# A change to a kernel

A Trainium2 kernel in Tile. Each change is traced through the code before it is run; then its result is given, and at the end why.

## The inputs

From the reference program:

~~~python
D_MODEL = 2048
BATCH = 1
SEQ = 512
DEPTH = 1
D_MIX = D_MODEL
D_FF = 4 * D_MODEL
CONV_W = 4
CHUNK = 64
EPS = 1e-6
ROPE_BASE = 10000.0
RWKV_LN_EPS = 64e-5
GDN_HEADS = 4
GDN_DK = D_MIX // 16
GDN_DV = D_MIX // 16
GDN_QK = GDN_HEADS * GDN_DK
GDN_V = GDN_HEADS * GDN_DV
GDN_PW = 2 * GDN_QK + 2 * GDN_V + 2 * GDN_HEADS
RET_HEADS = 4
RET_DV = D_MIX // 16
RET_DK = RET_DV // 2
RET_QK = RET_HEADS * RET_DK
RET_V = RET_HEADS * RET_DV
RET_PW = 2 * RET_QK + 2 * RET_V
M2_HEADS = 8
M2_HEADDIM = D_MIX // 32
M2_GROUPS = 2
M2_STATE = 128
M2_W = M2_HEADS * M2_HEADDIM
M2_BC = M2_GROUPS * M2_STATE
M2_PW = 2 * M2_W + 2 * M2_BC + M2_HEADS
RW_HEADS = 8
RW_N = D_MIX // 32
RW_W = RW_HEADS * RW_N
RW_W_LORA = 32
RW_A_LORA = 32
RW_G_LORA = 96
RW_PW = 3 * RW_W + RW_W_LORA + RW_A_LORA + RW_G_LORA
P_TOTAL = GDN_PW + RET_PW + M2_PW + RW_PW
kernel_name = 'hybrid_parallel_heads_block'
_first_inputs = setup_inputs
_narrow_inputs = setup_inputs
~~~

The reference program's inputs, by name, type and shape:

~~~text
x: float32 [1, 512, 2048]
norm1_w: float32 [1, 2048]
w_in: float32 [1, 2048, 6832]
gdn_conv_w: float32 [1, 4, 1536]
gdn_a_log: float32 [1, 4]
gdn_dt_bias: float32 [1, 4]
gdn_norm_w: float32 [1, 128]
ret_norm_w: float32 [1, 512]
m2_conv_w: float32 [1, 4, 1024]
m2_conv_b: float32 [1, 1024]
m2_a_log: float32 [1, 8]
m2_dt_bias: float32 [1, 8]
m2_d: float32 [1, 8]
m2_norm_w: float32 [1, 512]
rw_mu: float32 [1, 1696]
rw_w0: float32 [1, 512]
rw_w_up: float32 [1, 32, 512]
rw_a0: float32 [1, 512]
rw_a_up: float32 [1, 32, 512]
rw_g_up: float32 [1, 96, 512]
rw_k_k: float32 [1, 512]
rw_k_a: float32 [1, 512]
rw_r_k: float32 [1, 8, 64]
rw_ln_w: float32 [1, 512]
rw_ln_b: float32 [1, 512]
w_out: float32 [1, 2048, 2048]
norm2_w: float32 [1, 2048]
w_ffn_up: float32 [1, 2048, 8192]
w_ffn_down: float32 [1, 8192, 2048]
final_norm_w: float32 [2048]
~~~

## The kernel

This version passes the check below. Parts that the changes do not touch are left out, as marked.

~~~python
import math
from contextlib import ExitStack
import numpy as np
import concourse.bass as bass
import concourse.tile as tile
from concourse import mybir
from concourse._compat import with_exitstack
F32 = mybir.dt.float32
F32R = mybir.dt.float32r
AF = mybir.ActivationFunctionType
ALU = mybir.AluOpType
AX = mybir.AxisListType
PSUM = bass.MemoryType.PSUM
T = 512
D = 2048
DFF = 8192
EPS = 1e-6
RW_EPS = 64e-5
DECAY_C = 0.5 * math.exp(-0.5)
GDN0, RET0, M20, RW0 = 0, 2056, 3592, 5136
ORDER = [("D", 0), ("A", 0), ("D", 1), ("A", 1), ("C", 0), ("D", 2), ("A", 2), ("C", 1), ("D", 3), ("A", 3),
         ("B", 0), ("B", 1)]
QUANTUM = 4
def _blocks():
# ... lines 25 to 27 left out
    for kind, j in ORDER:
# ... lines 29 to 32 left out
        elif kind == "C":
            out += [r(M20 + 1024 + 128 * j), r(M20 + 1280 + 128 * j)]
            out += [r(M20 + o + 256 * j) for o in (512, 640, 0, 128)]
        else:
            out += [r(RET0 + 128 * j), r(RET0 + 256 + 128 * j)]
            out += [r(RET0 + o + 256 * j) for o in (512, 640, 1024, 1152)]
    return out
BLOCKS = _blocks()
NBLK = len(BLOCKS)
_P = {}
# ... lines 43 to 48 left out
NPAR = _np
_C = {}
# ... lines 51 to 57 left out
NCON = _nc
_L = ["reset", "dmask", "cos", "sin"]
def _consts():
    c = np.zeros((128, NCON), np.float32)
    wide = np.zeros((4, 128, 512), np.float32)
    def put(n, a):
        if n in _L:
            wide[_L.index(n)] = a
            return
        o, w = _C[n]
        c[:, o:o + w] = np.broadcast_to(a, (128, w)) if np.ndim(a) < 2 else a
    p = np.arange(128)
    i, j = p[:, None], p[None, :]
# ... lines 71 to 82 left out
    def level(r, n, b):
        cc = np.arange(n)[None, :]
        return (r // (2 * b) == cc // (2 * b)) & (r % (2 * b) >= b) & (cc % (2 * b) < b)
# ... lines 86 to 104 left out
    def put(n, a, k=0):
        o, _ = _P[n]
        a = np.asarray(a)
        if a.ndim == 1:
            a = a[:, None]
        c[:a.shape[0], o + k:o + k + a.shape[1]] = a
# ... lines 111 to 125 left out
def _arrays(x):
# ... lines 127 to 129 left out
    for b, cols in enumerate(BLOCKS):
        part = w[:, :, cols].reshape(2, 8, 128, len(cols)).transpose(0, 2, 1, 3)
        if len(cols) == 128:
            win[b] = part
        else:
            win[b].reshape(2, 128, 1024)[:, :, :8 * len(cols)] = part.reshape(2, 128, -1)
    wout = x["w_out"][0].reshape(8, 2, 128, 4, 512).transpose(3, 0, 2, 1, 4)
    wup = x["w_ffn_up"][0].reshape(2, 8, 128, 64, 128).transpose(3, 0, 2, 1, 4)
    wdn = x["w_ffn_down"][0].reshape(32, 2, 128, 4, 512).transpose(0, 3, 2, 1, 4)
    lora = np.zeros((128, 1024), np.float32)
    lora[:96, :512] = x["rw_g_up"][0]
    lora[96:, :512] = x["rw_a_up"][0]
    lora[:32, 512:] = x["rw_w_up"][0]
    c = np.ascontiguousarray
    return {
        "x": c(x["x"][0]),
        "norms": c(np.stack([x["norm1_w"][0], x["norm2_w"][0], x["final_norm_w"]])),
        "win": c(win.reshape(NBLK, 2, 128, 1024)),
        "wout": c(wout.reshape(4, 8, 128, 1024)),
        "wup": c(wup.reshape(64, 2, 128, 1024)),
        "wdn": c(wdn.reshape(32, 4, 128, 1024)),
        "lora": lora,
        "params": _params(x),
        "consts": _consts()[0],
        "wide": _consts()[1],
    }
class Ctx:
    pass
@with_exitstack
def tile_trunk(ctx: ExitStack, tc: tile.TileContext, ins, out):
    nc = tc.nc
    V, A, PE, G = nc.vector, nc.scalar, nc.tensor, nc.gpsimd
    pool = lambda name, bufs, **kw: ctx.enter_context(tc.tile_pool(name=name, bufs=bufs, **kw))
    cp = pool("c", 1)
    pa = pool("a", 8)
    pw = pool("w", 3)
    pd = pool("d", 1, space=bass.MemoryType.DRAM)
    mix = ExitStack()
    c2 = mix.enter_context(tc.tile_pool(name="c2", bufs=1))
    ps = mix.enter_context(tc.tile_pool(name="s", bufs=1))
    pp = pool("pp", 2, space=PSUM)
    pm = pool("pm", 6, space=PSUM)
    NS, NM = 26, 6
    S = lambda n="s", dt=F32: ps.tile([128, 512], dt, tag="s", name=n, bufs=NS)
    M = lambda n="m": ps.tile([128, 1024], F32, tag="m", name=n, bufs=NM)
    BK = lambda n="bk": pm.tile([128, 512], F32, tag="bk", name=n)
    small = lambda n, w: ps.tile([128, w], F32, tag=f"q{w}", name=n, bufs=6)
    E128 = lambda n: ps.tile([128, 128], F32, tag="e", name=n, bufs=8)
    E8 = lambda n: E128(n).rearrange("p (c j) -> p c j", c=8)
    def keep_o(m, o):
        o_tiles[m] = pd.tile([128, 512], F32, tag=f"o{m}", name=f"o{m}")
        nc.sync.dma_start(o_tiles[m], o)
    ident = cp.tile([128, 128], F32, name="ident")
    con = c2.tile([128, NCON], F32, name="con")
    par = c2.tile([128, NPAR], F32, name="par")
    wide = {}
    def C(n, a=0, w=None):
        if n in _L:
            if n not in wide:
                wide[n] = S(n)
                nc.scalar.dma_start(wide[n], ins["wide"][_L.index(n)])
            return wide[n][:, a:a + (w or 512)]
        return con[:, _C[n][0] + a:_C[n][0] + a + (w or _C[n][1])]
    Pm = lambda n, a=0, w=1: par[:, _P[n][0] + a:_P[n][0] + a + w]
    def bc(ap, shape):
        return ap.broadcast_to(shape)
    def hidden(p):
        return 8 * (p // 4) + p % 4, 8 * (p // 4) + 4 + p % 4
    EARLY = 4
    hq = [pd.tile([128, 8, 4, 256], F32, tag=f"h1_{c}", name=f"h1_{c}") for c in range(8)]
    e11 = [pd.tile([128, 256], F32, tag=f"e{p}", name=f"e{p}") for p in range(EARLY)]
    seq = [(ins["win"][b, q], 8 * len(BLOCKS[b])) for b in range(NBLK) for q in range(2)]
    seq += [(ins["wout"][n, q], 1024) for n in range(4) for q in (6, 7, 0, 1)]
    seq += 2 * [(ins["wout"][n, q], 1024) for n in range(4) for q in (4, 5, 2, 3)]
    seq += [(ins["wup"][hidden(p)[0], q], 1024) for p in range(EARLY) for q in range(2)]
    raws, halves = {}, {}
    st = {"l": 0, "s": 0, "n": 0}
    def halves_of(i, w):
        if 2 <= i < 4:
            return S("wh", F32R), S("wl", F32R)
        return new_halves()
    homes = {"hi": [(pw, 3)], "lo": [(pw, 3)], "raw": [(pw, 3)]}
    at = {t: -1 for t in homes}
    def rotating(tag, dt):
        at[tag] = i = (at[tag] + 1) % sum(n for _, n in homes[tag])
        for p, n in homes[tag]:
            if i < n:
                return p.tile([128, 1024], dt, tag=tag, name=tag, bufs=n)
            i -= n
    def new_halves():
        return [rotating(t, F32R) for t in ("hi", "lo")]
    def new_raw():
        return rotating("raw", F32)
    def ahead(more=0, by=V, splits=True):
        while True:
            if splits and st["s"] < min(st["l"], st["n"] + 2 + more):
                r, w = raws.pop(st["s"])
                h, l = halves_of(st["s"], w)
                A.copy(h[:, :w], r[:, :w])
                by.tensor_tensor(l[:, :w], r[:, :w], h[:, :w].bitcast(F32), op=ALU.subtract)
                halves[st["s"]] = (h, l)
                st["s"] += 1
            elif st["l"] < min(len(seq), st["n"] + 4 + more):
                ap, w = seq[st["l"]]
                r = new_raw()
                nc.sync.dma_start(r[:, :w], ap[:, :w])
                raws[st["l"]] = (r, w)
                st["l"] += 1
            else:
                return
    def wd(c, i, j, s, q):
        return ins["wdn"][4 * c + 2 * i + q, 2 * j + s]
    sums = {}
    def add_weights():
        late = None
        for c in range(8):
            for s in range(2):
                for q in range(2):
                    for m, y in ((5, wd(c, 0, 0, s, q)), (7, wd(c, 1, 1, s, q))):
                        h = yield
                        pace = cp.tile([128, 2], F32, tag="pace", name="pace", bufs=8)
                        A.copy(pace[:, 0:1], h[:, 0:1].bitcast(F32))
                        G.tensor_tensor(pace[:, 1:2], pace[:, 0:1], mhalf[:, 0:1], op=ALU.mult)
                        d = sums[m, c, s, q] = pd.tile([128, 1024], F32, tag=f"t{m}{c}{s}{q}", name="t")
                        G.dma_start(d, wd(c, 0, 1, s, q))
                        if late:
                            G.dma_start(*late, accum_op=ALU.add, max_dma_last_dim=1024)
                        late = d, y
        yield
        G.dma_start(*late, accum_op=ALU.add, max_dma_last_dim=1024)
    adding = add_weights()
    next(adding)
    def add_one(h):
        try:
            adding.send(h)
        except StopIteration:
            pass
    def weights(more=0):
        ahead(more)
        w = halves.pop(st["n"])
        st["n"] += 1
        return w
    def split(dst_h, dst_l, src):
        A.copy(dst_h, src)
        V.tensor_tensor(dst_l, src, dst_h.bitcast(F32), op=ALU.subtract)
    mhalf = cp.tile([128, 16], F32, name="mhalf")
    phalf = cp.tile([128, 16], F32, name="phalf")
    G.memset(mhalf, -0.5)
    G.memset(phalf, 0.5)
    warm = small("warm", 2)
    A.activation(warm, mhalf[:, 0:2], AF.Tanh)
    EN = mybir.EngineType
    order = []
    def in_order(*engines):
        if order:
            order.pop().__exit__(None, None, None)
        if engines:
            order.append(tc.manual_schedule(engines=set(engines)))
            order[0].__enter__()
    in_order(EN.PE, EN.SP, EN.Activation, EN.DVE)
    xt = {}
    def load_x(t):
        xt[t] = [S(f"x{t}_{i}") for i in range(4)]
        for i in range(4):
            nc.sync.dma_start(xt[t][i], ins["x"][128 * t:128 * t + 128, 512 * i:512 * i + 512])
    load_x(0)
    nc.scalar.dma_start(ident, ins["consts"][:, 0:128])
# ... lines 297 to 300 left out
    def rsqrt(dst, src, n):
        G.tensor_tensor(dst, src, mhalf[:, :n], op=ALU.pow)
    def squares(ss, src, i):
        A.activation(S("junk"), src, AF.Square, accum_out=ss[:, i:i + 1])
    def mean_rsqrt(src, ss=None):
        s1 = small("s1", 2)
        if ss is None:
            ss = small("ss", 4)
            for i in range(4):
                squares(ss, src[i], i)
        V.tensor_reduce(s1[:, 0:1], ss, axis=AX.X, op=ALU.add)
        V.tensor_scalar(s1[:, 0:1], s1[:, 0:1], 1.0 / D, EPS, op0=ALU.mult, op1=ALU.add)
        rsqrt(s1[:, 1:2], s1[:, 0:1], 1)
        return s1[:, 1:2]
    def norm_i(src, rs, row, dst, i):
        V.scalar_tensor_tensor(dst[i], src[i], rs, row[i], op0=ALU.mult, op1=ALU.mult)
    def norm(src, rs, row, dst):
        for i in range(4):
            norm_i(src, rs, row, dst, i)
    def norm_T(xn, ah, al, t, chunks=range(4)):
        for i in chunks:
            bk = BK()
            for k in range(4):
                PE.transpose(bk[:, 128 * k:128 * k + 128], xn[i][:, 128 * k:128 * k + 128], ident)
            c = slice(128 * t, 128 * t + 128)
            split(ah[i][:, :, c], al[i][:, :, c], bk.rearrange("p (k t) -> p k t", k=4))
    AT = lambda n: pa.tile([128, 4, 512], F32R, tag="a", name=n)
    ahi = [AT(f"ah{i}") for i in range(4)]
    alo = [AT(f"al{i}") for i in range(4)]
    rs = [mean_rsqrt(xt[0])]
    norm(xt[0], rs[0], nrow, xt[0])
    rs.append(mean_rsqrt(xt[1]))
    ahead(-2, splits=False)
    load_x(2)
# ... lines 335 to 340 left out
    ahead(by=G)
    norm_T(xt[1], ahi, alo, 1, (2, 3))
    rs.append(mean_rsqrt(xt[2]))
    norm(xt[2], rs[2], nrow, xt[2])
    rs.append(mean_rsqrt(xt[3]))
    nc.sync.dma_start(par, ins["params"])
    ahead(2)
    nc.sync.dma_start(con[:, 128:], ins["consts"][:, 128:])
    lora = M("lora")
    nc.sync.dma_start(lora, ins["lora"])
    hb, omu, oka, hn, hmd = (c2.tile([128, w], F32, name=n) for n, w in
                             (("hb", 8), ("omu", 14), ("oka", 4), ("hn", 9), ("hmd", 8)))
    def derived():
        A.mul(hb[:, 0:4], Pm("w0", 0, 4), 0.5)
        A.mul(hb[:, 4:8], Pm("a0", 0, 4), 0.5)
        V.tensor_scalar(omu, Pm("mu0", 0, 14), -1.0, 1.0, op0=ALU.mult, op1=ALU.add)
        V.tensor_scalar(oka, Pm("ka", 0, 4), -1.0, 1.0, op0=ALU.mult, op1=ALU.add)
        A.mul(hn[:, 0:5], Pm("gnw", 0, 5), 0.5)
        A.mul(hmd, Pm("md", 0, 8), 0.5)
    blk = [0]
    def proj():
        w = len(BLOCKS[blk[0]])
        blk[0] += 1
        acc = pp.tile([128, 512], F32, tag="pp", name="acc")
        n = 0
        for q in range(2):
            h, l = weights()
            for k in range(8):
# ... lines 369 to 371 left out
                for a, b in ((wh, rh), (wh, rl), (wl, rh)):
                    PE.matmul(acc[:w], a, b, start=n == 0, stop=n == 47)
                    n += 1
                    if n % QUANTUM == 0 and n < 48:
                        yield "Q"
        ahead()
# ... lines 378 to 380 left out
    def lora_proj():
        wts = [halves.pop(i) for i in range(4)]
        st["n"] = 4
        accs = [pp.tile([128, 512], F32, tag="pp", name="acc") for _ in range(2)]
        for th in range(2):
            ts = slice(256 * th, 256 * th + 256)
            for b in range(2):
                w, n = len(BLOCKS[b]), 0
                for kk in range(16):
                    h, l = wts[2 * b + kk // 8]
# ... lines 391 to 393 left out
                    for x, y in ((wh, rh), (wh, rl), (wl, rh)):
                        PE.matmul(accs[b][:w, ts], x, y, start=n == 0, stop=n == 47)
                        n += 1
                for i in range(4) if th == 0 else ():
                    norm_T(xt[2 + b], ahi, alo, 2 + b, (i,))
                    if b == 0:
# ... lines 400 to 407 left out
    def shift(acc, mu, om, rows=slice(0, 128), dst=None):
        m = dst if dst is not None else S("mix")
        A.activation(m[rows], acc[rows], AF.Copy, scale=om[rows])
        V.scalar_tensor_tensor(m[rows, 1:512], acc[rows, 0:511], mu[rows], m[rows, 1:512], op0=ALU.mult, op1=ALU.add)
        return m
    keep = c2.tile([128, 4, 60], F32, name="keep")
    lx = {}
    def lora_blocks():
# ... lines 416 to 431 left out
        b3 = bk[:, 0:64].rearrange("p (c k) -> p c k", c=4)
        beta, dt, la = keep[:, :, 0:4], keep[:, :, 4:16], keep[:, :, 16:28]
        A.activation(beta, b3[:, :, 0:4], AF.Tanh, scale=0.5)
        V.tensor_scalar(beta, beta, 0.5, 0.5, op0=ALU.mult, op1=ALU.add)
        u = ps.tile([128, 6, 48], F32, tag="u6", name="u", bufs=1)
# ... lines 437 to 448 left out
        V.tensor_scalar(u[:, 5], u[:, 0], 0.0, None, op0=ALU.max)
        V.tensor_tensor(dt, v(4), v(5), op=ALU.add)
        ea = small("ea", 12)
        A.activation(ea, Pm("alog", 0, 12), AF.Exp)
        V.scalar_tensor_tensor(la, dt, -1.0, bc(ea.unsqueeze(1), (128, 4, 12)), op0=ALU.mult, op1=ALU.mult)
        lx["beta"], lx["dt"], lx["la"] = beta, dt, la
        yield 12
        lc = small("lc", 48)
# ... lines 457 to 460 left out
        ex = c2.tile([128, 3, 4, 12], F32, name="ex")
        A.activation(ex.rearrange("p a c k -> p (a c k)"), bk[:, 0:144], AF.Exp)
        lx["eg"], lx["etail"], lx["etot"] = ex[:, 0], ex[:, 1], ex[:, 2]
    def inverse_base(LT16, cnt):
        XT16 = E8("XT16")[:, :cnt]
        V.tensor_copy(XT16, bc(C("i16").unsqueeze(1), (128, cnt, 16)))
        for i in range(15, 0, -1):
            xi, tm = E8("xi")[:, :cnt], E8("xm")[:, :cnt]
            w = slice(i, 16)
            V.stream_shuffle(xi[:, :, w], XT16[:, :, w], [(p // 16) * 16 + i for p in range(32)])
            V.tensor_tensor(tm[:, :, w], xi[:, :, w], bc(LT16[:, :, i:i + 1], (128, cnt, 16 - i)), op=ALU.mult)
            V.tensor_tensor(XT16[:, :, w], XT16[:, :, w], tm[:, :, w], op=ALU.subtract)
            yield 1
        return XT16
    def rwkv(j):
# ... lines 476 to 520 left out
        AR = M("AR").rearrange("p (c x t) -> p c x t", c=8, x=2)
        KB = M("KB").rearrange("p (c x t) -> p c x t", c=8, x=2)
# ... lines 523 to 531 left out
        VX = [v3(S("VX0")), v3(S("VX1"))]
# ... lines 533 to 545 left out
        KT = []
        for h in range(2):
# ... lines 548 to 551 left out
            A.copy(kt, v3(bk))
            KT.append(kt)
            yield 1
        Ph = []
        for h in range(2):
            p = M("Ph").rearrange("p (c x t) -> p c x t", c=8, x=2)
            for q in range(2):
# ... lines 559 to 565 left out
                yield 1
            Ph.append(p)
        rb = (half[1], half[0])
        cm = S("cm")
# ... lines 570 to 578 left out
        XT = v3(S("XT"))
# ... lines 580 to 582 left out
        def quad(fn_l, fn_r):
            bk = v3(BK())
            for c in range(8):
                for h in range(2):
                    PE.matmul(bk[rb[h], c], fn_l(h, c), fn_r(h, c), start=True, stop=True)
            return bk
        X = v3(S("X"))
# ... lines 590 to 592 left out
        U = v3(S("U"))
# ... lines 594 to 617 left out
        Y = v3(S("Y"))
        Sx = None
        for c in range(8):
            Z = E128("Z")[:, 0:64]
            zb = BK("zb")
            for h in range(2):
                if Sx is not None:
                    PE.matmul(zb[rb[h], 0:64], AR[half[h], c, 0], Sx[half[h]], start=True, stop=False)
                PE.matmul(zb[rb[h], 0:64], Ph[h][half[h], c, 0], VX[h][half[h], c], start=Sx is None, stop=True)
# ... lines 627 to 632 left out
            V.tensor_scalar(VX[1][0:64, c], xb[0:64, 0:64], nn2[0:64, c:c + 1], None, op0=ALU.mult)
            if c < 7 and Sx is not None:
                sg = E128("sg")[:, 0:64]
                V.tensor_scalar(sg, Sx, gc[:, c:c + 1], None, op0=ALU.mult)
            yield 2
            Sn = None
            if c < 7:
# ... lines 640 to 643 left out
                if Sx is None:
                    V.tensor_scalar(Sn, sb[:, 0:64], gc[:, c:c + 1], None, op0=ALU.mult)
                else:
                    V.scalar_tensor_tensor(Sn, sb[:, 0:64], gc[:, c:c + 1], sg, op0=ALU.mult, op1=ALU.add)
            yb = BK("yb")
            for h in range(2):
                PE.matmul(yb[half[h], 0:64], Ph[h][:, c, 1], VX[h][:, c], start=True, stop=Sx is None)
                if Sx is not None:
                    PE.matmul(yb[half[h], 0:64], AR[half[h], c, 1], Sx[half[h]], start=False, stop=True)
            A.copy(Y[:, c], yb[:, 0:64])
# ... lines 654 to 681 left out
    def conv(acc, wname, blkno, bias=None):
        o = S("cv")
        w = lambda i: Pm(wname, 4 * blkno + i)
        if bias is None:
            A.activation(o, acc, AF.Copy, scale=w(3))
        else:
            A.activation(o, acc, AF.Identity, scale=w(3), bias=bias)
        for s in (1, 2, 3):
            V.scalar_tensor_tensor(o[:, s:512], acc[:, 0:512 - s], w(3 - s), o[:, s:512], op0=ALU.mult, op1=ALU.add)
        return o
    def silu2(dst, x):
        th = S("th")
        A.activation(th, x, AF.Tanh, scale=0.5)
        V.scalar_tensor_tensor(dst, th.rearrange("p (c t) -> p c t", c=4), 1.0, x.rearrange("p (c t) -> p c t", c=4),
                               op0=ALU.add, op1=ALU.mult)
    def q4(ap):
        return ap.rearrange("p (c t) -> p c t", c=4)
    def decays(k):
        lam = q4(S("lam"))
        V.tensor_tensor(lam, bc(C("mgt").unsqueeze(1), (128, 4, 128)), bc(lx["la"][:, :, k:k + 1], (128, 4, 128)), op=ALU.mult)
        return lam
    def decayT(lam):
        bk = BK()
        for c in range(4):
            PE.matmul(bk[:, 128 * c:128 * c + 128], lam[:, c], C("uincl"), start=True, stop=True)
        e = S("e")
        A.activation(e, bk, AF.Exp)
        return q4(e)
    def gdn(h):
        KQ = M("KQ").rearrange("p (c x t) -> p c x t", c=4, x=2)
# ... lines 712 to 724 left out
        def four_T(src):
            bk = q4(BK())
            for c in range(4):
                PE.transpose(bk[:, c], src(c), ident)
            return bk
        def sums(bk, ss):
            jk = q4(S("jk"))
            A.activation(jk, bk, AF.Square)
            V.tensor_reduce(ss, jk, axis=AX.X, op=ALU.add)
# ... lines 734 to 748 left out
        LT, QT = q4(S("LT")), q4(S("QT"))
# ... lines 750 to 767 left out
        XT = q4(S("XT"))
# ... lines 769 to 771 left out
        def four(fn_l, fn_r):
            bk = q4(BK())
            for c in range(4):
                PE.matmul(bk[:, c], fn_l(c), fn_r(c), start=True, stop=True)
            return bk
        X = q4(S("X"))
# ... lines 778 to 780 left out
        U = q4(S("U"))
# ... lines 782 to 818 left out
        O = q4(S("O"))
        Sx = None
        for c in range(4):
            if Sx is None:
                R = vs[:, c]
            else:
                zb = BK("zb")
                PE.matmul(zb[:, :128], KQ[:, c, 0], Sx, start=True, stop=True)
                R = E128("R")
# ... lines 828 to 839 left out
            if c < 3:
# ... lines 841 to 843 left out
                if Sx is None:
                    V.tensor_copy(Sn, sb[:, :128])
                else:
                    V.scalar_tensor_tensor(Sn, Sx, gt[:, c:c + 1], sb[:, :128], op0=ALU.mult, op1=ALU.add)
            yb = BK("yb")
            PE.matmul(yb[:, :128], QT[:, c], Yc, start=True, stop=True)
            if Sx is None:
                A.copy(O[:, c], yb[:, :128])
            else:
                V.tensor_tensor(O[:, c], yb[:, :128], oi, op=ALU.add)
            Sx = Sn
# ... lines 855 to 867 left out
    def tposes(dst, src):
        bk = q4(BK())
        for c in range(4):
            PE.transpose(bk[:, c], src[:, 128 * c:128 * c + 128], ident)
        if dst is not None:
            A.copy(dst, bk)
        return bk
    def ssd(g):
# ... lines 876 to 883 left out
        tposes(Bt, B2)
        Mh.append(decayT(lam))
        lam = decays(6 + 4 * g)
        x2 = M("x2").rearrange("p (c y) -> p c y", c=4)
# ... lines 888 to 894 left out
        V.tensor_tensor(cb, bk, bc(C("uincl").unsqueeze(1), (128, 4, 128)), op=ALU.mult)
        Mh.append(decayT(lam))
        lam = decays(7 + 4 * g)
        xc1 = S("xc1")
        silu2(q4(xc1), conv((yield from proj()), "mconv", 2 * g + 1, Pm("mconvb", 2 * g + 1)))
        tposes(x2[:, :, 0:128], xc)
        Mh.append(decayT(lam))
        for hh in range(4):
            V.tensor_tensor(Mh[hh], Mh[hh], cb, op=ALU.mult)
# ... lines 904 to 907 left out
        dt8 = ps.tile([128, 4, 4], F32, tag="dt8", name="dt8", bufs=2)
        V.tensor_scalar(dt8, lx["dt"][:, :, 4 + 4 * g:8 + 4 * g], 0.125, None, op0=ALU.mult)
        xd = M("xd").rearrange("p (c y) -> p c y", c=4)
        V.tensor_tensor(h4(xd), h4(x2), bc(dt8.unsqueeze(3), (128, 4, 4, 64)), op=ALU.mult)
# ... lines 912 to 929 left out
        H = None
        for c in range(4):
            if H is not None:
                qb = BK("qb")
                PE.matmul(qb[:, 0:256], C2[:, 128 * c:128 * c + 128], H, start=True, stop=True)
                oi = ps.tile([128, 256], F32, tag="oi2", name="oi2", bufs=2)
# ... lines 936 to 938 left out
            if c < 3:
                sb = BK("sb")
                PE.matmul(sb[:, 0:256], Bt[:, c], xd[:, c], start=True, stop=True)
                Hn = ps.tile([128, 256], F32, tag="H", name="H", bufs=2)
                if H is None:
                    A.copy(Hn, sb[:, 0:256])
                else:
                    V.tensor_tensor(Hn.rearrange("p (h v) -> p h v", h=4), H.rearrange("p (h v) -> p h v", h=4),
                                    bc(lx["etot"][:, c, 4 + 4 * g:8 + 4 * g].unsqueeze(2), (128, 4, 64)), op=ALU.mult)
                    V.tensor_tensor(Hn, Hn, sb[:, 0:256], op=ALU.add)
                H = Hn
# ... lines 950 to 967 left out
    def ret(j):
        swap = [i ^ 1 for i in range(32)]
        def rot(acc):
            q = S("rq")
            A.copy(q, acc)
            r = S("rr")
            V.tensor_tensor(r, q, C("cos"), op=ALU.mult)
            V.stream_shuffle(q, q, swap)
            V.tensor_tensor(q, q, C("sin"), op=ALU.mult)
            V.tensor_tensor(r, r, q, op=ALU.add)
            return r
# ... lines 979 to 991 left out
        PT = [q4(S("PT0")), q4(S("PT1"))]
        def scores(hh):
            bk = q4(BK())
            for c in range(4):
                PE.matmul(bk[:, c], kr[half[hh], c], qr[half[hh], c], start=True, stop=True)
            V.tensor_tensor(PT[hh], bk, bc(C("dmask", 128 * (2 * j + hh), 128).unsqueeze(1), (128, 4, 128)), op=ALU.mult)
# ... lines 998 to 1005 left out
        R = q4(S("R"))
# ... lines 1007 to 1015 left out
        for hh in range(2):
# ... lines 1017 to 1031 left out
            V.tensor_tensor(oc, oc, bc(rs.unsqueeze(2), (128, 4, 128)), op=ALU.mult)
            ocs.append(oc)
            yield 3
        yield 8
        for hh in range(2):
            bk = q4(BK())
            for c in range(4):
                PE.transpose(bk[:, c], ocs[hh][:, c], ident)
            o = S("oB")
            V.scalar_tensor_tensor(q4(o), bk, hn[:, 1 + 2 * j + hh:2 + 2 * j + hh], q4(zg[hh]), op0=ALU.mult, op1=ALU.mult)
            keep_o(4 + 2 * j + hh, o)
    units = {"D": rwkv, "A": gdn, "C": ssd, "B": ret}
    active = []
    def tick():
        for a in list(active):
            a[1] -= 1
            while a[1] <= 0:
                w = next(a[0], None)
                if w is None:
                    active.remove(a)
                    break
                a[1] = w
    def run(gen):
        for v in gen:
            if v == "P":
                active.append([gen, 1])
                return
            tick()
    def og_load(g):
        ol = []
        for i in range(4):
            ol.append(S("ol"))
            nc.scalar.dma_start(ol[i], o_tiles[4 * g + i])
        return ol
    run(lora_blocks())
    ols = {}
    for kind, j in ORDER:
        if (kind, j) == ORDER[-1]:
            ols = {g: og_load(g) for g in (3, 0)}
        run(units[kind](j))
    groups = {}
    def og(g, ol):
        hi, lo = AT(f"oh{g}"), AT(f"ol{g}")
        groups[g] = [(hi[:, i], lo[:, i]) for i in range(4)]
        for i in range(4):
            split(*groups[g][i], ol[i])
    def wout(accs, order, ts=range(4)):
        last = len(order) * 2 - 1
        for qi in range(len(order) * 2):
            h, l = weights()
            grp = groups[order[qi // 2]]
            for acc, t in zip(accs, ts):
                tt = slice(128 * t, 128 * t + 128)
                for k in range(2):
                    gh, gl = grp[2 * (qi % 2) + k]
                    ws = slice(512 * k, 512 * k + 512)
                    PE.matmul(acc, gh[:, tt], h[:, ws], start=qi == 0 and k == 0, stop=False)
                    PE.matmul(acc, gl[:, tt], h[:, ws], start=False, stop=False)
                yield "Q"
            for acc, t in zip(accs, ts):
                tt = slice(128 * t, 128 * t + 128)
                for k in range(2):
                    gh, gl = grp[2 * (qi % 2) + k]
                    ws = slice(512 * k, 512 * k + 512)
                    PE.matmul(acc, gh[:, tt], l[:, ws], start=False, stop=qi == last and k == 1)
    def wout_add(accs, n, ts=range(4)):
        for acc, t in zip(accs, ts):
            V.tensor_tensor(ht[t][n], ht[t][n], acc, op=ALU.add)
    for g in (3, 0):
        og(g, ols[g])
    accs = [BK("wo") for _ in range(4)]
    for _ in wout(accs, (3, 0)):
        tick()
    while active:
        tick()
    in_order()
    mix.close()
    w4 = ctx.enter_context(tc.tile_pool(name="w4", bufs=1, reuse_waits="tile"))
    for t in homes:
        homes[t].append((w4, 1))
    early = ExitStack()
    pf = early.enter_context(tc.tile_pool(name="f", bufs=1, reuse_waits="tile"))
    outs = ExitStack()
    po = outs.enter_context(tc.tile_pool(name="og", bufs=1, reuse_waits="tile", side="right"))
    S = lambda n="s", dt=F32: pf.tile([128, 512], dt, tag="s", name=n, bufs=2)
    R = lambda n: pf.tile([128, 512], F32, tag="n", name=n, bufs=4)
    small = lambda n, w: pf.tile([128, w], F32, tag=f"q{w}", name=n, bufs=6)
    ht = [[pf.tile([128, 512], F32, tag="h", name=f"h{t}_{n}", bufs=16) for n in range(4)] for t in range(4)]
    HT = lambda n: po.tile([128, 512], F32R, tag="h1", name=n, bufs=16)
    hr = [[pd.tile([128, 512], F32, tag=f"hr{t}_{n}", name=f"hr{t}_{n}") for n in range(4)] for t in range(4)]
    def load_h(n, t):
        nc.sync.dma_start(ht[t][n], ins["x"][128 * t:128 * t + 128, 512 * n:512 * n + 512])
    nrow2 = [R(f"n2w{i}") for i in range(4)]
    todo = []
    def step():
        while todo:
            todo[0][1] -= 1
            if todo[0][1] > 0:
                return
            w = next(todo[0][0], None)
            if w is not None:
                todo[0][1] = w
                return
            todo.pop(0)
    def bring():
        for t in range(4):
            load_h(1, t)
            yield 1
        for g in (2, 1):
            groups[g] = [(HT("obh"), HT("obl")) for _ in range(4)]
            ol = []
            for i in range(4):
                ol.append(S("ol"))
                nc.sync.dma_start(ol[i], o_tiles[4 * g + i])
                if i:
                    split(*groups[g][i - 1], ol[i - 1])
                yield 1
            split(*groups[g][3], ol[3])
        for n in (2, 3):
            for t in range(4):
                load_h(n, t)
                yield 1
        for i in range(4):
            nc.sync.dma_start(nrow2[i], ins["norms"][1:2, 512 * i:512 * i + 512].broadcast_to([128, 512]))
            yield 1
    for t in range(4):
        load_h(0, t)
    wout_add(accs, 0)
    todo.append([bring(), 1])
    for n in range(1, 4):
        accs = [pp.tile([128, 512], F32, tag="pp", name="acc") if n == 1 and t < 2 else BK("wo") for t in range(4)]
        for _ in wout(accs, (3, 0)):
            step()
        wout_add(accs, n)
    opnd = {}
    ready = set()
    def operand(name, tile_):
        opnd[name] = [tile_(f"{name}{x}").rearrange("p a t -> p (a t)").rearrange("p (k t) -> p k t", k=8) for x in "hl"]
    def turn(name, src, tt, c):
        bk = BK()
        for k in range(4):
            PE.transpose(bk[:, 128 * k:128 * k + 128], src[:, 128 * k:128 * k + 128], ident)
        hi, lo = (x[:, 4 * c:4 * c + 4, 128 * tt:128 * tt + 128] for x in opnd[name])
        split(hi, lo, bk.rearrange("p (k t) -> p k t", k=4))
    def spill(t):
        for n in range(4):
            G.dma_start(hr[t][n], ht[t][n])
    def norm_first(t, ss):
        rs = mean_rsqrt(None, ss)
        spill(t)
        yield 1
        for i in range(4):
            norm_i(ht[t], rs, nrow2, ht[t], i)
            yield 1
        for i in range(4):
            turn(("a11", "a12")[i // 2], ht[t][i], t, i % 2)
            yield 1
    def norm_second(ss):
# ... lines 1190 to 1204 left out
        ready.add("s1")
        s2 = {p: S("s2") if p in pairs[:2] else a11[p] for p in pairs}
        for p in pairs[2:]:
            V.tensor_tensor(a21[p], a11[p], a21[p], op=ALU.subtract)
# ... lines 1209 to 1226 left out
    def pass2(th):
        ts = (2 * th, 2 * th + 1)
        ss = [small("ss", 4) for _ in ts]
        for n in range(4):
            accs = [BK("wo") for _ in ts]
            for _ in wout(accs, (2, 1), ts):
                step()
            wout_add(accs, n, ts)
            for t in ts:
                squares(ss[t % 2], ht[t][n], n)
        return ss
    PROD = {1: "a11", 2: "a12", 3: "s4", 4: "a22", 5: "s1", 6: "s2", 7: "s3"}
    units = [(p, m) for p in range(32) for m in (((1, 2) if p >= EARLY else ()) + (5, 6, 7, 3, 4))]
    rw, uh, bank = {}, {}, {}
    def load_pair(p):
        for b, (f, q) in (("11", (0, 0)), ("21", (0, 1)), ("12", (1, 0)), ("22", (1, 1))):
            rw[p, b] = new_raw() if (p == 0) or b == "21" else RW("raw2")
            nc.sync.dma_start(rw[p, b], ins["wup"][hidden(p)[f], q])
    def prepare(u):
        if u >= len(units):
            return
        p, m = units[u]
        a, b = {1: ("11", None), 5: ("11", "12"), 6: ("11", "22"), 3: ("22", None),
                7: ("12", "22"), 2: ("21", None), 4: ("11", "21")}[m]
        r = rw[p, a]
        if b:
            V.tensor_tensor(r, r, rw[p, b], op=ALU.add)
        h, l = uh[u] = new_halves()
        A.copy(h, r)
        V.tensor_tensor(l, r, h.bitcast(F32), op=ALU.subtract)
    def product(acc, m, h, l, between=None):
        rh, rl = opnd[PROD[m]]
        for k in range(8):
            wh, wl = h[:, 128 * k:128 * k + 128], l[:, 128 * k:128 * k + 128]
            PE.matmul(acc, wh, rh[:, k], start=k == 0, stop=False)
            PE.matmul(acc, wh, rl[:, k], start=False, stop=False)
            PE.matmul(acc, wl, rh[:, k], start=False, stop=k == 7)
            if between:
                between()
    def xbank(p):
        if p < EARLY:
            if p % 2 == 0:
                bank["e"] = pp.tile([128, 512], F32, tag="pp", name="x")
            return bank["e"][:, 256 * (p % 2):256 * (p % 2) + 256]
        return pp.tile([128, 512], F32, tag="pp", name="x")[:, 0:256]
    in_order(EN.PE, EN.Pool)
    ss = pass2(0)
    operand("a11", AT)
    operand("a12", AT)
    for t in range(2):
        todo.append([norm_first(t, ss[t]), 1])
    ss = pass2(1)
    while todo:
        step()
    outs.close()
    pu2 = ExitStack()
    po = pu2.enter_context(tc.tile_pool(name="op", bufs=1, reuse_waits="tile", side="right"))
    OT = lambda n: po.tile([128, 4, 512], F32R, tag="op", name=n, bufs=6)
    for name, home in (("s1", AT), ("s2", AT), ("s4", OT), ("s3", OT), ("a22", OT)):
        operand(name, home)
    todo.append([norm_second(ss), 1])
    step()
    X = {}
    ct0 = cp.tile([128, 512], F32, name="ct0")
    for j in range(2 * EARLY):
        p, m = j // 2, 1 + j % 2
        h, l = weights(2)
        if j == 2 * EARLY - 3:
            load_pair(0)
        if j >= 2 * EARLY - 3:
            prepare(j + 3 - 2 * EARLY)
        if m == 1:
            X[p] = xbank(p)
            product(X[p], 1, h, l, step)
            c11 = ct0[:, 256 * (p % 2):256 * (p % 2) + 256]
            A.copy(c11, X[p])
        else:
            z = BK("z")[:, 0:256]
            product(z, 2, h, l, step)
            V.tensor_tensor(c11, c11, z, op=ALU.add)
            A.activation(c11, c11, AF.Relu)
            A.activation(c11, c11, AF.Square)
            G.dma_start(e11[p], c11)
    DPROD = {1: 2, 2: 1, 3: 0, 4: 4, 5: 6, 6: 7, 7: 5}
    DORD = [(1, 5, 6, 3, 2, 4, 7)] * 7 + [(1, 5, 6, 3, 2, 7, 4)]
    SUM = {6: (5, 3), 4: (5, 2)}
    USES = {1: 1, 5: 3, 3: 2, 2: 2, 7: 1}
    dseq, dslab, dh, dop, dr = [], {}, {}, {}, {}
    for c in range(8):
        for s in range(2):
            for j, m in enumerate(DORD[c]):
                if c == 0 and s == 0:
                    dseq.append(("x", 0, m))
                for i in range(2):
                    dslab[c, s, m, i] = len(dslab)
                    dseq.append(("w", c, s, m, i))
                k = 7 * s + j - 8
                if c < 7 and k >= 0:
                    dseq.append(("x", c + 1, DORD[c + 1][k]))
                if c > 0 and s == 0 and j == 0:
                    dseq.append(("x", c, DORD[c][6]))
    ds = {"l": 0, "s": 0, "w": 0}
    ring = []
    def down_load():
        if ds["l"] >= len(dseq):
            return False
        e = dseq[ds["l"]]
        if e[0] == "w":
            _, c, s, m, i = e
            m = SUM[m][1] if m in SUM else m
            e = ("w", c, s, m, i)
        if e in dr:
            ds["l"] += 1
            return True
        n = sum(n for _, n in homes["raw"])
        if len(ring) >= n and ring[-n][0] > 0:
            return False
        if e[0] == "x":
            src, uses = hq[e[1]][:, DPROD[e[2]]].rearrange("p k t -> p (k t)"), 1
        else:
            src = sums[m, c, s, i] if m in (5, 7) else wd(c, m != 1, m == 3, s, i)
            uses = USES[m]
        r = new_raw()
        nc.sync.dma_start(r, src)
        dr[e] = [uses, r]
        ring.append(dr[e])
        ds["l"] += 1
        return True
    def down_ahead(i):
        while ds["s"] < len(dseq):
            e = dseq[ds["s"]]
            if e[0] == "w" and dslab[e[1:]] > i + 3:
                break
            while ds["l"] <= ds["s"]:
                assert down_load()
            if e[0] == "x":
                both = AT("x").rearrange("p a t -> p (a t)")
                h, l = dop[e[1:]] = both[:, :1024], both[:, 1024:]
            else:
                h, l = dh[e[1:]] = new_halves()
            if e[0] == "w" and e[3] in SUM:
                _, c, s, m, q = e
                r, other = (dr["w", c, s, x, q] for x in SUM[m])
                V.tensor_tensor(r[1], r[1], other[1], op=ALU.add)
                other[0] -= 1
            else:
                r = dr[e]
            A.copy(h, r[1])
            V.tensor_tensor(l, r[1], h.bitcast(F32), op=ALU.subtract)
            r[0] -= 1
            ds["s"] += 1
        while ds["l"] < ds["s"] + 5 and down_load():
            pass
    post, cts = [], {}
    def combine(p, m, acc):
        if p not in cts:
            cts[p] = pu.tile([128, 8, 256], F32, tag="ct", name="ct", bufs=2)
            if p < EARLY:
                A.copy(cts[p][:, 2], X[p])
        ct = cts[p]
        if m == 1:
            A.copy(ct[:, 2], acc)
        elif m == 2:
            x = cts[p, 2] = pu.tile([128, 256], F32, tag="c11", name="c11", bufs=2)
            V.tensor_tensor(x, ct[:, 2], acc, op=ALU.add)
        elif m == 5:
            A.copy(ct[:, 5], acc)
        elif m == 6:
            V.tensor_tensor(ct[:, 0], ct[:, 2], acc, op=ALU.add)
        elif m == 7:
            V.tensor_tensor(ct[:, 3], ct[:, 0], acc, op=ALU.add)
            V.tensor_tensor(ct[:, 1:5:3], bc(ct[:, 5:6], (128, 2, 256)), ct[:, 0:4:3], op=ALU.subtract)
            if p < EARLY:
                nc.sync.dma_start(ct[:, 2], e11[p])
            else:
                A.activation(ct[:, 2], cts[p, 2], AF.Relu)
                A.activation(ct[:, 2], ct[:, 2], AF.Square)
        elif m == 3:
            V.tensor_tensor(ct[:, 1], ct[:, 1], acc, op=ALU.add)
            A.activation(ct[:, 1:5:3], ct[:, 1:5:3], AF.Relu)
            A.activation(ct[:, 1:5:3], ct[:, 1:5:3], AF.Square)
        else:
            V.tensor_tensor(ct[:, 3], ct[:, 3], acc, op=ALU.add)
            A.activation(ct[:, 3], ct[:, 3], AF.Relu)
            A.activation(ct[:, 3], ct[:, 3], AF.Square)
            V.tensor_tensor(ct[:, 5:7], ct[:, 2:4], ct[:, 3:5], op=ALU.subtract)
            V.tensor_tensor(ct[:, 7], ct[:, 6], ct[:, 2], op=ALU.subtract)
            V.tensor_tensor(ct[:, 0], ct[:, 1], ct[:, 7], op=ALU.add)
            nc.scalar.dma_start(hq[p // 4][:, :, p % 4], ct)
    for u, (p, m) in enumerate(units):
        if u < 3:
            while todo and not (u < 2 and ("s1", "s2")[u] in ready):
                step()
        if u == 2:
            early.close()
            mid = ExitStack()
            pu = mid.enter_context(tc.tile_pool(name="u", bufs=1, reuse_waits="tile"))
            RW = lambda n: pu.tile([128, 1024], F32, tag="r2", name=n, bufs=6)
            load_pair(1)
            load_pair(2)
        prepare(u + 3)
        if u > 2 and u + 4 < len(units) and units[u + 4][0] != units[u + 3][0] and units[u + 3][0] < 30:
            load_pair(units[u + 3][0] + 2)
        if u + 4 >= len(units):
            down_ahead(u - len(units))
        if u % 7 == 4:
            add_one(uh[u][0])
        acc = BK("p")[:, 0:256]
        product(acc, m, *uh.pop(u))
        post.append((p, m, acc))
        while u > 1 and post:
            combine(*post.pop(0))
    in_order(EN.PE, EN.Pool)
    mid.close()
    pu2.close()
    pg = ctx.enter_context(tc.tile_pool(name="g", bufs=1, reuse_waits="tile"))
    homes["raw"].append((pg, 6))
    S = lambda n="s", dt=F32: pg.tile([128, 512], dt, tag="s", name=n, bufs=2)
    small = lambda n, w: pg.tile([128, w], F32, tag=f"q{w}", name=n, bufs=6)
    kept = {(m, s, t): pg.tile([128, 512], F32, tag="m", name=f"m{m}", bufs=16)
            for s in range(2) for m in (1, 5, 6, 7) for t in range(2)}
    ht = [[pg.tile([128, 512], F32, tag="h", name=f"h{t}_{n}", bufs=16) for n in range(4)] for t in range(4)]
    for n in range(4):
        for t in range(4):
            G.dma_start(ht[t][n], hr[t][n])
    def down(c, s, m, i, accs):
        down_ahead(dslab[c, s, m, i])
        h, l = dh.pop((c, s, m, i))
        hi, lo = dop[c, m]
        for t in range(2):
            for k in range(2):
                kk = 2 * i + k
                ws = slice(512 * k, 512 * k + 512)
                xh, xl = (x[:, 256 * kk + 128 * t:256 * kk + 128 * t + 128] for x in (hi, lo))
                PE.matmul(accs[t], xh, h[:, ws], start=kk == 0, stop=False)
                PE.matmul(accs[t], xh, l[:, ws], start=False, stop=False)
                PE.matmul(accs[t], xl, h[:, ws], start=False, stop=kk == 3)
    add = lambda x, y: V.tensor_tensor(x, x, y, op=ALU.add)
    sub = lambda x, y: V.tensor_tensor(x, x, y, op=ALU.subtract)
    for c in range(7):
        for s in range(2):
            for m in DORD[c]:
                accs = [BK("dn") for _ in range(2)]
                for i in range(2):
                    down(c, s, m, i, accs)
                for t in range(2):
                    if m in (2, 3, 4):
                        x = ht[t + 2 * (m == 4)][s + 2 * (m == 3)]
                    else:
                        x = kept[m, s, t]
                    if c == 0 and m in (1, 5, 6, 7):
                        A.copy(x, accs[t])
                    else:
                        add(x, accs[t])
    fw = AT("fw").bitcast(F32)
    frow = [fw[:, i] for i in range(4)]
    for i in range(4):
        nc.gpsimd.dma_start(frow[i], ins["norms"][2:3, 512 * i:512 * i + 512].broadcast_to([128, 512]))
    fss = [small("fss", 4) for _ in range(4)]
    def finish(t, n):
        squares(fss[t], ht[t][n], n)
        V.tensor_tensor(ht[t][n], ht[t][n], frow[n], op=ALU.mult)
    def write(t):
        s1 = small("s1", 2)
        V.tensor_reduce(s1[:, 0:1], fss[t], axis=AX.X, op=ALU.add)
        V.tensor_scalar(s1[:, 0:1], s1[:, 0:1], 1.0 / D, EPS, op0=ALU.mult, op1=ALU.add)
        rsqrt(s1[:, 1:2], s1[:, 0:1], 1)
        for i in range(4):
            if i % 2:
                A.activation(ht[t][i], ht[t][i], AF.Copy, scale=s1[:, 1:2])
            else:
                V.tensor_scalar(ht[t][i], ht[t][i], s1[:, 1:2], None, op0=ALU.mult)
            (nc.sync, nc.scalar)[i % 2].dma_start(out[0, 128 * t:128 * t + 128, 512 * i:512 * i + 512], ht[t][i])
    c = 7
    for s in range(2):
        for m in DORD[c]:
            accs = [BK("dn") for _ in range(2)]
            for i in range(2):
                down(c, s, m, i, accs)
            for t in range(2):
                x1, x5, x6, x7 = (kept[j, s, t] for j in (1, 5, 6, 7))
                c11, c12, c21, c22 = ht[t][s], ht[t][2 + s], ht[2 + t][s], ht[2 + t][2 + s]
                if m == 1:
                    add(x1, accs[t])
                    add(c11, x1)
                elif m == 5:
                    add(x5, accs[t])
                    add(c12, x5)
                    add(c22, x5)
                elif m == 6:
                    add(x6, accs[t])
                    add(x6, x1)
                    sub(c12, x6)
                elif m == 7:
# ... lines 1521 to 1524 left out
                    finish(2 + t, 2 + s)
                else:
                    u, n = t + 2 * (m == 4), s + 2 * (m == 3)
                    add(ht[u][n], accs[t])
                    finish(u, n)
                    if s == 1 and m in (2, 4):
                        write(u)
    in_order()
def kernel(**inputs):
# ... lines 1534 to 1537 left out
    for name, a in _arrays(inputs).items():
        arrays[f"in_{name}_dram"] = a
        ins[name] = nc.dram_tensor(f"in_{name}_dram", a.shape, mybir.dt.from_np(a.dtype), kind="ExternalInput").ap()
    out = nc.dram_tensor("out_0_dram", (1, T, D), F32, kind="ExternalOutput").ap()
# ... lines 1542 to 1546 left out
~~~

## The check

Each version is built for the chip and then run in the instruction-level simulator with its race detector on. The run must end, and the outputs must be finite and agree with the reference within bounds. A version can fail by a data race, a semaphore race, a deadlock, NaN or inf, wrong values, a read of memory that it has not written, or a refusal by the build. The simulator fills memory that was never written with NaN and refuses most reads of bytes that still belong to an earlier tile. Tile gives a tile its slot at its first write; tiles of one tag take their slots in the order in which the code first writes them, while other ready work may be reordered; a deadlock over slots is found when the kernel is built.

## Change 1, to the kernel above

~~~diff
--- before.py
+++ after.py
@@ -1315,7 +1315,7 @@
     for c in range(8):
         for s in range(2):
             for j, m in enumerate(DORD[c]):
-                if c == 0 and s == 0:
+                if c == 0 and s == 0 and j > 2:
                     dseq.append(("x", 0, m))
                 for i in range(2):
                     dslab[c, s, m, i] = len(dslab)
@@ -1327,6 +1327,15 @@
                     dseq.append(("x", c, DORD[c][6]))
     ds = {"l": 0, "s": 0, "w": 0}
     ring = []
+    def first_operand(j):
+        e = ("x", 0, DORD[0][j])
+        if e not in dr:
+            dr[e] = RW("raw2")
+            nc.sync.dma_start(dr[e], hq[0][:, DPROD[e[2]]].rearrange("p k t -> p (k t)"))
+        else:
+            both = AT("x").rearrange("p a t -> p (a t)")
+            dop[e[1:]] = both[:, :1024], both[:, 1024:]
+            split(*dop[e[1:]], dr[e])
     def down_load():
         if ds["l"] >= len(dseq):
             return False
@@ -1427,8 +1436,13 @@
         prepare(u + 3)
         if u > 2 and u + 4 < len(units) and units[u + 4][0] != units[u + 3][0] and units[u + 3][0] < 30:
             load_pair(units[u + 3][0] + 2)
-        if u + 4 >= len(units):
-            down_ahead(u - len(units))
+        left = len(units) - u
+        if left in (9, 8, 7):
+            first_operand(9 - left)
+        if left in (6, 5, 4):
+            first_operand(6 - left)
+        if left <= 4:
+            down_ahead(-left)
         if u % 7 == 4:
             add_one(uh[u][0])
         acc = BK("p")[:, 0:256]
~~~

### Trace

1. Diff, in order.
   - `dseq` loop: entries `("x", 0, m)` for j = 0, 1, 2 (m = 1, 5, 6) vanish. This changes the raw-ring sequence and its slot phase.
   - `first_operand(j)`: the first call loads `hq[0]` into an `RW("raw2")` tile (tag `r2`, 6 slots). The second call takes an `AT("x")` tile (tag `a`, 8 slots), fills `dop` and splits.
   - Unit loop: loads at `left` 9, 8, 7; splits at 6, 5, 4; `down_ahead(-left)` from `left <= 4`, which equals the old argument.

2. Do the new names cover the removed entries? `DORD[0][0..2]` is 1, 5, 6. `left` 9, 8, 7 gives j = 0, 1, 2, and 6, 5, 4 gives the same j again with `e in dr`. `down(0, 0, 1/5/6, ...)` reads `dop[c, m]` with keys (0,1), (0,5), (0,6), exactly `e[1:]`. The raw tile under `dr[e]` is not a `[uses, r]` list, but no remaining `dseq` entry has that key, so neither `down_load` nor `down_ahead` meets it.

3. Is `hq[0]` complete? It is written by `nc.scalar.dma_start(hq[p // 4][:, :, p % 4], ct)` for p = 0..3. The read is traced at p = 30, after those writes, and Tile tracks the DRAM tile. The shape is 4 × 256 = 1024 per row, as the raw tile. Closed.

4. Are there `r2` slots? Each pair after pair 0 takes three (`"11"`, `"12"`, `"22"`), so pairs 30 and 31 fill six. At `left` 11, `prepare(u + 3)` makes pair 30's last product (m = 4). The three loads at 9, 8, 7 therefore wait only on uses already traced. Closed.

5. Are there `a` slots? a11, a12, s1, s2 take 2 each, all eight. The last m = 1 product is at `left` 7, the last m = 2 at `left` 6. The splits at 6 and 5 take a11's two slots, and the split at 4 takes one of a12's. All wait on earlier products. `A.copy` and the DVE subtract work on SBUF operands. Closed.

6. Raw ring phase. Before `w4` joins, the modulus is 3. `_blocks` and `proj` are partly left out. The block count is read from widths: 2 lora blocks (`lora_proj` loops over two), C and B six each twice, and the remaining columns give A 4 × 4 and D 4 × 3, in all 54. The widths agree: 54 blocks cover 52 × 128 + 176 = 6832 = `P_TOTAL`.
   - `seq` has 108 + 16 + 32 + 8 = 164 loads. At `homes[t].append((w4, 1))`, the last `weights()` had n = 111, so l = 115 and `at["raw"]` = 114 mod 3 = 0.
   - The other 49 loads under modulus 4 give 1. `load_pair(0)` adds 4, giving 1. Pairs 1..31 add one each, giving 0.

7. Down loads before `pg`, n = 4. At `left` 4 the first entry is now slab 0, and 0 > -4 + 3, so it breaks. The prefetch loads w1,0 (index 1), w1,1 (2), w5,0 (3, the single `w4` slot), w5,1 (0), then stops on `ring[-4][0] > 0`.
   - `left` 3: w1,0 converted; w3,0 goes to index 1.
   - `left` 2: w1,1 converted; w3,1 goes to index 2.
   - `left` 1: w5,0 converted, uses 3 → 2; the guard blocks further loads.
   - So `at["raw"]` = 2, and w5,0 sits in `w4` with two uses outstanding: m = 6 and m = 4 (`SUM = {6: (5, 3), 4: (5, 2)}`).

8. After `homes["raw"].append((pg, 6))`, n = 10. `down_ahead(0)` converts w5,1, so s = 4. The prefetch (l < 9) reaches ("x", 0, 3). `len(ring)` is 6, below 10, so the guard passes. `rotating` gives index 3, which is `w4` with one slot, held by w5,0. Does anything else free that slot? The tag has `bufs=1`, so the x3 load must wait for the last access of w5,0.

9. The old sequence needs comparing, since it also loaded into held slots. There, with x1, x5, x6 in the ring, w5,0 was at index 1, x6 at 3 and w3,0 at 0. The next load, w3,1, went to a three-slot `pw` tag, where w3,0 could be freed by slab 6. Counting halves: 113 splits before the append, two of them in `S`, leave index 2; 51 more and 216 units leave index 1; slab k is at (2 + k) mod 4. Slab 5, waiting on w3,1, is the `w4` half, and slab 6 is a `pw` half, so slab 6 can be written ahead on engines that `in_order(EN.PE, EN.Pool)` leaves free. That order had an exit.

10. The new order: w5,0's last access is slab 10 (m = 4, i = 0), `V.tensor_tensor(r[1], r[1], other[1], op=ALU.add)` followed by `A.copy(h, r[1])` and the subtract. The other operand w2,0 comes through `pg` (index 5), so it arrives. The destination halves are the obstacle: slab 10 is index 0 in `pw`. Slabs 6, 7, 8 are indices 0, 1, 2 and take the three `pw` slots before it in tag order.
    - Slabs 6 and 7 are m = 3, and their matmuls read `dop[0, 3]`, made from x3.
    - Slab 8 (m = 2) comes after them in the fixed PE order, so it is not released either.
    - Hence slab 10 waits for a product that needs x3; x3 waits for `w4`; `w4` waits for slab 10.

11. Could reordering break this? PE is under `in_order(EN.PE, EN.Pool)`, so m = 4 or m = 2 cannot pass m = 3. Four hi slots hold slabs 6 to 9 whatever SP, Activation and DVE reorder. The `assert down_load()` does not fire, because tracing regards x3 as loaded. The cycle lies in the slots, the need for x3 and the ordered PE.

12. Forecast: names, reads and the early operand tiles close. The certain fault is the shifted ring: x3 lands in the lone `w4` raw slot while w5,0 still has its m = 4 use, forming a cycle through the halves and the ordered PE. The slot search should find it as a deadlock when the kernel is built. The remaining doubt is the block count, derived from widths.

Verdict before the run: it deadlocks (chance of passing: 8 in 100).

### Result

The version deadlocked.

~~~text
DeadlockException: Deadlock detected!
Tile raw_17683 (needed by I-17684, InstDMACopy from kernel.py::1359) is waiting for a slot of tag 'raw' (without tag= or offset=, a tile's tag is its name) of pool 'w4' (bufs=1); all of that tag's slots are held by raw_17486.
Tile hi_17826 (needed by I-17829, InstTensorCopy from kernel.py::1383) is waiting for a slot of tag 'hi' (without tag= or offset=, a tile's tag is its name) of pool 'w' (bufs=3); all of that tag's slots are held by hi_17744, hi_17766, hi_17785.
Tile raw_17861 (needed by I-17862, InstDMACopy from kernel.py::1359) is waiting for a slot of tag 'raw' (without tag= or offset=, a tile's tag is its name) of pool 'w' (bufs=3); all of that tag's slots are held by raw_17488, raw_17857, raw_17859.
Tile hi_17899 (needed by I-17901, InstTensorCopy from kernel.py::1383) is waiting for a slot of tag 'hi' (without tag= or offset=, a tile's tag is its name) of pool 'w4' (bufs=1); all of that tag's slots are held by hi_17807.
Tile raw_17921 (needed by I-17922, InstDMACopy from kernel.py::1359) is waiting for a slot of tag 'raw' (without tag= or offset=, a tile's tag is its name) of pool 'g' (bufs=6); all of that tag's slots are held by raw_17702, raw_17748, raw_17789, raw_17831, raw_17881, raw_17903.
If the tiles on a line above must be live at the same time, raise bufs= for their tag or give some of them another tag.
  line 1556, in kernel: with tile.TileContext(nc) as tc:
~~~

## Trying a fix

Steps 8 and 10 found it: `raw_17684` is x3, waiting in `w4` for w5,0, `raw_17486`; `hi_17826` is slab 10, behind `hi_17744`, `hi_17766`, `hi_17785`, slabs 6 to 8. Widening the ring must make its next index 4, the first `pg` slot, instead of 3.

~~~diff
--- before.py
+++ after.py
@@ -1455,4 +1455,5 @@
     pu2.close()
     pg = ctx.enter_context(tc.tile_pool(name="g", bufs=1, reuse_waits="tile"))
+    at["raw"] = sum(n for _, n in homes["raw"]) - 1
     homes["raw"].append((pg, 6))
     S = lambda n="s", dt=F32: pg.tile([128, 512], dt, tag="s", name=n, bufs=2)
~~~

x3, x2, w2,0, w2,1, x4 and x7 take the six `pg` slots, so m = 3 can run and slab 10 follows. Then w7,0 takes index 0 and may be traced before w5,1's last use in slab 11, but that use needs nothing from w7. Index 3 returns only with w1,1 of s = 1, after slab 10. From there `ring[-10]` names the true previous occupant. No space is added; the early operands, never yet simulated, are the remaining risk. Chance of passing: 88 in 100.

The patched version passed the check.

The run confirms that starting the widened ring at index 4 clears the deadlock, and the early operands pass too; the patched version was not run on a chip. The patch cures the fault for the check and gives up no part of the change. The forecast's "From there" is one load early: at `w1,1` of s = 1, `ring[-10]` is `w3,1`, while index 3 held `w5,0`. That guard stays inexact just after the append. The tile of x3 in the message is `raw_17683`; 17684 is the number of the DMA that fills it.

## Why change 1 failed

The rule, from the message and the slot rule: a one-slot tag frees only after its holder's last access, so a load into it may not be something that this access waits for.

The guard could not see this: `len(ring)` is 6 and `n` is 10, so it passes. Before the change, the phase of the ring protected these lines: the first load after the append was `w3,1`, at index 1 in `pw`.

On a chip. The build stops while the instructions are being ordered, so no program exists and nothing reaches a chip.

The trace in hindsight. The forecast before the first run was right, with the right cause. Steps 7, 8 and 10 decided it: `w5,0` in `w4`, x3 sent to the same slot, slab 10 behind three `pw` halves.

The `p = 30` of step 3 holds only for the reads at `left` 9 and 8; the one at `left` 7 is traced at p = 31, still after the writes.

Step 6 rested on the block count, derived from widths because `_blocks` is partly left out. The message's `w4` holder supports the phase that this count gives. Step 9's exit for the old order is supported by the original kernel's pass. The early operands of steps 2 to 5 were first simulated in the patched version, which passed.

To carry over. When entries are removed from a load sequence that rotates over pools of unequal slot counts, recompute the index at which each pool joins, and check whether the next load lands on a slot whose holder's last use depends on that load.
